# A change to a kernel

A Trainium2 kernel in raw Bass. Each change is traced through the code before it is run; then its result is given, and at the end why.

## The inputs

From the reference program:

~~~python
D_MODEL = 1024
BATCH = 1
SEQ = 256
DEPTH = 1
CTX_LEN = 256
GRID_W = 64
GLA_HEADS = 4
GLA_DK = 128
GLA_DV = 256
GLA_RANK = 16
GLA_TAU = 16.0
GLA_CHUNK = 64
GLA_QK = GLA_HEADS * GLA_DK
GLA_V = GLA_HEADS * GLA_DV
RET_HEADS = 4
RET_DK = 128
RET_DV = 256
RET_CHUNK = 128
RET_QK = RET_HEADS * RET_DK
RET_V = RET_HEADS * RET_DV
ROPE_BASE = 10000.0
N_GROUPS = 4
EXPERTS_PER_GROUP = 8
N_EXPERTS = N_GROUPS * EXPERTS_PER_GROUP
TOP_K = 2
EXPERT_FF = 256
MOE_BLOCK = 128
NORM_EPS = 1e-6
IN_SPLITS = (GLA_QK, GLA_QK, GLA_V, GLA_V, GLA_RANK, GLA_RANK,
             RET_QK, RET_QK, RET_V, RET_V, D_MODEL, D_MODEL)
IN_WIDTH = sum(IN_SPLITS)
HEAD_DIM = 64
ROPE_THETA = 10000.0
EPS = 1e-6
ATTN_SCALE = HEAD_DIM ** -0.5
Q_BLOCK = 128
DSA_HEADS = 8
DSA_Q_RANK = 256
DSA_KV_RANK = 128
IDX_HEADS = 8
IDX_DIM = 64
IDX_SCALE = IDX_HEADS ** -0.5 * IDX_DIM ** -0.5
DSA_TOPK_MAX = 256
NSA_HEADS = 8
NSA_KV_HEADS = 2
NSA_GROUP = NSA_HEADS // NSA_KV_HEADS
CMP_BLOCK = 32
def setup_inputs(seed=0):
    out = dict(first_inputs(seed))
    for name, value in second_inputs(seed + 1).items():
        if name != "x":
            out[name + "_2"] = value
    return out
def setup_inputs(seed=0):
    import zlib
    import numpy as np
    out = dict(_drawn_inputs(seed))
    spreads = {}
    factors = {'b_router_group': 8.0,
     'b_router_expert': 2.759,
     'norm1_g_2': 2.772,
     'dsa_cq_g_2': 3.261,
     'dsa_ckv_g_2': 8.0,
     'idx_k_ln_g_2': 3.867,
     'idx_k_ln_b_2': 4.706,
     'dsa_qn_g_2': 8.0,
     'dsa_kn_g_2': 8.0,
     'nsa_cmp_pe_2': 8.0,
     'nsa_qn_g_2': 8.0,
     'nsa_kn_g_2': 8.0,
     'norm2_g_2': 8.0,
     'mem_norm_g_2': 8.0,
     'xq_norm_g_2': 8.0,
     'xk_norm_g_2': 8.0,
     'norm3_g_2': 9.602}
    for name, (base, spread) in spreads.items():
        noise = np.random.default_rng([zlib.crc32(name.encode()), seed]).standard_normal(out[name].shape)
        drawn = base * np.exp(spread * noise) if base else spread * noise
        out[name] = __import__('jax').numpy.asarray(drawn.astype(out[name].dtype))
    for name, factor in factors.items():
        out[name] = (out[name] * factor).astype(out[name].dtype)
    return out
~~~

## The kernel

This version passes the check below. Parts that the changes do not touch are left out, as marked.

~~~python
import numpy as np
import concourse.bass as bass
from concourse import mybir
from contextlib import ExitStack
F32 = mybir.dt.float32
U32 = mybir.dt.uint32
ALU = mybir.AluOpType
ACT = mybir.ActivationFunctionType
AX = mybir.AxisListType
P = 128
L = 256
NT = L // P
D = 1024
KD = D // P
# ... lines 15 to 23 left out
HD = 64
# ... lines 25 to 35 left out
def const_layout():
    sizes = [("ident", P), ("perm", P), ("upper", P), ("ones", P), ("lower", P), ("after", P),
# ... lines 38 to 40 left out
    at, where = 0, {}
    for name, n in sizes:
        where[name] = (at, n)
        at += n
    return where, at
def constants():
    where, n = const_layout()
    c = np.zeros((P, n), np.float32)
    def put(name, a):
        at, m = where[name]
        c[:a.shape[0], at:at + m] = a.reshape(a.shape[0], m)
# ... lines 52 to 58 left out
    put("ones", np.ones((P, P)))
# ... lines 60 to 66 left out
    rel = t[None, None, :] - s.T[:, :, None]
# ... lines 68 to 71 left out
    put("qdec", np.broadcast_to(qdec[None], (P, 2, HEADS, L)))
    kdec = np.stack([np.exp((L - 1.0 - s.T)[:, :, None] * lgf), np.exp(s.T[:, :, None] * lgb)], 1) * DK ** -0.5
# ... lines 74 to 80 left out
    ang2 = s.T[:, :, None] * inv
# ... lines 82 to 88 left out
    put("cmask", np.where(end <= s.T[:, :, None], 0.0, -BIG))
    put("tie4", np.broadcast_to(4.0 - np.arange(4), (P, 4)))
    put("slots", np.broadcast_to(np.arange(64), (P, 64)))
    put("tie32", np.broadcast_to(32.0 - np.arange(32), (P, 32)))
    return c
class Count:
    def __init__(self):
        self.n = 0
    def one(self):
        self.n += 1
        return self.n
# ... lines 100 to 104 left out
def offsets(table):
    at, where = 0, {}
    for name, n in table:
        where[name] = (at, n)
        at += n
    return where, at
# ... lines 111 to 193 left out
def program(nc, stream, cdram, coldram, rowdram, biasdram, x, ctxt, cvec, wlr_d, wr_d, mem, wukv_d, out):
# ... lines 195 to 198 left out
    with st:
        def sb(name, shape):
            return st.enter_context(nc.sbuf_tensor(name, shape, F32))
        def sem(name):
            return st.enter_context(nc.semaphore(name))
        ring = sb("ring", [P, RING, TW])
        consts = sb("consts", [P, nconst])
        cols = sb("cols", [P, ncol])
        rows = sb("rows", [P, nrow])
        hTl = sb("hTl", [P, KD * L])
        hTc = sb("hTc", [P, KD * L])
        arena = sb("arena", [P, 26624])
        cv = sb("cv", [P, KD * 2])
        sc = sb("sc", [P, KD * 2])
        mod1 = sb("mod1", [P, 32])
        mod2 = sb("mod2", [P, 16])
        wr = sb("wr", [P, KD * 36])
        ss = sb("ss", [P, 4])
        ms = sb("ms", [P, 4])
        rt = sb("rt", [P, 4])
        rs = sb("rs", [P, 4])
        mid = sb("mid", [P, 2 * 12])
        stats = sb("stats", [P, 2 * 6])
        mv = sb("mv", [P, 8 * NT * 2])
        hv = sb("hv", [P, 16])
        hr = sb("hr", [P, 16])
        wukv = sb("wukv", [P, 128])
# ... lines 226 to 231 stand in the diff
        ssum = sb("ssum", [P, 2 * 8])
        top8 = sb("top8", [P, 16])
        def C(name):
            at, n = where[name]
            return consts[:, at:at + n]
        def col(name, k):
            return cols[:, colat[name][0] + k:colat[name][0] + k + 1]
# ... lines 239 to 242 left out
        def region(at, *dims):
            n = int(np.prod(dims))
            v = arena[:, at:at + n]
# ... lines 246 to 250 left out
        ident, ones = C("ident"), C("ones")
# ... lines 252 to 307 left out
        R = region(17920, NT, 36, HD)
        R2 = region(0, NT, 36, HD)
# ... lines 310 to 316 left out
        KC, VC = region(7616, 2, HD), region(7744, 2, HD)
        KCD = region(7872, 2, 2, HD)
        kcT = region(8128, 2, 16)
        VD = region(8192, NT, HD)
        wsc = region(8320, NT, H2)
        gates = region(8336, NT, H2, 3)
        kr = region(8384, 2, HD)
        tm = [region(8576, 512), region(9088, 512)]
        sqa, sqb = region(22528, NT, 16, HD), region(24576, NT, 5, HD)
# ... lines 326 to 334 left out
        OA = region(0, NT, D)
        oT2 = region(2048, KD, L)
        xn3 = region(4608, NT, D)
        hT3 = region(FA, KD, L)
        qx, qxT = region(22528, NT, 512), region(23552, XH, L)
        xP = [region(24576, 512), region(25088, 512)]
        xPT = [region(25600, 512), region(26112, 512)]
        qsq = region(2048, NT * XH, XD)
# ... lines 343 to 350 stand in the diff
        acc = bank[4:8]
        tile_loaded = [sem(f"tile_loaded{k}") for k in range(RING)]
        tables_in, consts_in, x_in, out_done = sem("tables_in"), sem("consts_in"), sem("x_in"), sem("out_done")
        cv_in, cols_in, small_in = sem("cv_in"), sem("cols_in"), sem("small_in")
        rows_in, reload_in, bias_in, nfin_in = sem("rows_in"), sem("reload_in"), sem("bias_in"), sem("nfin_in")
        sum_ready, sum_taken = sem("sum_ready"), sem("sum_taken")
        ada_ready, rows_ready, adaT_ready, mod_ready = sem("ada_ready"), sem("rows_ready"), sem("adaT_ready"), sem("mod_ready")
        sc_ready = sem("sc_ready")
        squares, means, roots, normed = sem("squares"), sem("means"), sem("roots"), sem("normed")
        lr_ones, rows_zero = sem("lr_ones"), sem("rows_zero")
        la_ready, ctxk_ready = sem("la_ready"), sem("ctxk_ready")
        factors, scores, scores_taken, values, values_taken = (
            sem("factors"), sem("scores"), sem("scores_taken"), sem("values"), sem("values_taken"))
        head_var, head_root, og_ready = sem("head_var"), sem("head_root"), sem("og_ready")
        gbc_ready, mod2_ready, y_done, res_done = sem("gbc_ready"), sem("mod2_ready"), sem("y_done"), sem("res_done")
        rt_sub, rt_exp, rt_dv, rt_ev = sem("rt_sub"), sem("rt_exp"), sem("rt_dv"), sem("rt_ev")
        oh_ready, over_ready, acc_open = sem("oh_ready"), sem("over_ready"), sem("acc_open")
        class Round:
            def __init__(self, tag):
                self.g_done, self.u_done = sem(tag + "gates_done"), sem(tag + "ups_done")
                self.xg_ready, self.xg_taken = sem(tag + "gathered"), sem(tag + "gathered_taken")
                self.t_ready, self.t_taken = sem(tag + "turned"), sem(tag + "turned_taken")
                self.y_ready, self.y_taken = sem(tag + "downs_done"), sem(tag + "downs_taken")
                self.p_ready, self.pw_ready = sem(tag + "places"), sem(tag + "weighted")
                self.sil_ready, self.hid_ready = sem(tag + "silus"), sem(tag + "hidden")
                self.added = sem(tag + "added")
        main, more = Round("moe_"), Round("more_")
        main.ahead, more.ahead = 0, 1
        moved = sem("moved")
        more_loaded = [sem(f"more_loaded{k}") for k in range(RING)]
        moe_done, x2_ready = sem("moe_done"), sem("x2_ready")
        mem_in = sem("mem_in")
        head_ms, head_rt = sem("head_ms"), sem("head_rt")
        heads_ready, cT_ready, bl_ready = sem("heads_ready"), sem("cT_ready"), sem("bl_ready")
        idx_q_ready, pool_step = sem("idx_q_ready"), sem("pool_step")
        kc_ready, gates_ready = sem("kc_ready"), sem("gates_ready")
        idx_ready, idx_relu, idx_taken = sem("idx_ready"), sem("idx_relu"), sem("idx_taken")
        cs_ready, cs_sub, cs_exp = sem("cs_ready"), sem("cs_sub"), sem("cs_exp")
        s_ready, s_max, probs, pt_ready, pt_taken, av_done = (
            sem("s_ready"), sem("s_max"), sem("probs"), sem("pt_ready"), sem("pt_taken"), sem("av_done"))
# ... lines 391 to 397 stand in the diff
        @block.sync
        def _(sp):
            def load(t):
                if t >= RING:
                    kind, n = FREED[t - RING]
                    sp.wait_ge({"sum": sum_ready, "ada": ada_ready, "g": main.g_done, "u": main.u_done,
# ... lines 404 to 437 left out
        def _(pool):
# ... lines 439 to 448 left out
            turns = Count()
            for i in range(NT):
                src, dst = R[:, i, 16:24, :], R2[:, i, 16:24, :]
                cb = C("cos2")[:, 32 * i:32 * i + 32].unsqueeze(1).broadcast_to([P, H2, 32])
                sb_ = C("sin2")[:, 32 * i:32 * i + 32].unsqueeze(1).broadcast_to([P, H2, 32])
                x1, x2 = src[:, :, 0:32], src[:, :, 32:64]
                for half, (u, v, op) in enumerate(((x1, x2, ALU.subtract), (x2, x1, ALU.add))):
                    pool.tensor_tensor(pt1, u, cb, ALU.mult).then_inc(pool_step, 1)
                    turns.one()
                    pool.tensor_tensor(pt2, v, sb_, ALU.mult).then_inc(pool_step, 1)
                    pool.wait_ge(pool_step, turns.one())
# ... lines 460 to 489 stand in the diff
            act.dma_start(consts[:, 0:7 * P], cdram[:, 0:7 * P]).then_inc(tables_in, 16)
            act.dma_start(cv[:, :], cvec).then_inc(cv_in, 16)
            act.dma_start(cols[:, :], coldram).then_inc(cols_in, 16)
            act.dma_start(xr[:, 2:4, :], x.rearrange("b (i p) d -> p (b i) d", p=P)).then_inc(x_in, 16)
            act.dma_start(xr[:, 0:2, :], ctxt.rearrange("b (i p) d -> p (b i) d", p=P)).then_inc(x_in, 16)
            act.dma_start(wlr[0:33, :], wlr_d).then_inc(small_in, 16)
            act.dma_start(wr[:, :], wr_d).then_inc(small_in, 16)
            act.dma_start(wukv[:, :], wukv_d).then_inc(small_in, 16)
            taken = Count()
# ... lines 499 to 502 left out
            def copy(name, dst, func=ACT.Copy, scale=1.0, two=256):
                b = take(name)
                act.activation(dst, b[:, :].rearrange("p (a b) -> p a b", b=two), func, scale=scale).then_inc(sum_taken, 1)
                taken.one()
            def turn_scaled(name, dst, k, gain):
                b = take(name)
                for n in range(2):
                    act.activation(dst[:, 2 * k + n, :], b[:, 256 * n:256 * n + 256], ACT.Copy,
                                   scale=col(gain, 2 * k + n)).then_inc((act_step, sum_taken)[n], 1)
                step.one()
                taken.one()
# ... lines 514 to 523 stand in the diff
            act.activation(rt[:, 0:2], ms[:, 0:2], ACT.Sqrt).then_inc(roots, 1)
            act.wait_ge(cols_in, 16)
            for k in range(4):
                turn_scaled(f"mt{k}", mT2, k, "mem_norm")
            act.wait_ge(x_in, 32)
            act.wait_ge(normed, 2)
            row_squares(xr, 4)
            act.wait_ge(means, 2)
            act.activation(rt[:, 0:4], ms[:, 0:4], ACT.Sqrt).then_inc(roots, 1)
# ... lines 533 to 538 left out
            act.activation(hrt[:, 0:8], hms[:, 0:8], ACT.Sqrt).then_inc(head_rt, 1)
# ... lines 540 to 563 left out
            for n in range(8):
# ... lines 565 to 572 left out
                act.activation(spt[:, n % 2, :], spt[:, n % 2, :], ACT.Exp, scale=-1.0).then_inc(act_step, 1)
# ... lines 574 to 581 left out
            for d in range(2):
                for s in range(2):
                    b = take(f"e{d}{s}")
                    act.activation(kd_g[:, d, s, :], b[:, :], ACT.Exp, scale=-1.0 / TAU).then_inc(sum_taken, 1)
# ... lines 586 to 600 left out
            def decays(h):
# ... lines 602 to 615 left out
                for d in range(2):
                    for i in range(2):
                        act.activation(f[:, d, 128 * i:128 * i + 128], B[:, d, 128 * i:128 * i + 128], ACT.Exp,
                                       scale=-1.0 / TAU, bias=m[:, 0, d, i:i + 1]).then_inc(act_step, 1)
                        step.one()
                        act.activation(f[:, d, 256 + 128 * i:384 + 128 * i], B[:, d, 128 * i:128 * i + 128], ACT.Exp,
                                       scale=1.0 / TAU, bias=m[:, 1, d, i:i + 1]).then_inc(act_step, 1)
                        step.one()
                    act.activation(f[:, d, 512:768], B[:, d, :], ACT.Exp, scale=-1.0 / TAU).then_inc(act_step, 1)
                    step.one()
                    far, near = (128, 0) if d == 0 else (0, 128)
                    act.activation(f[:, d, 768:896], B[:, d, far:far + 128], ACT.Exp,
                                   scale=-1.0 / TAU, bias=m[:, 0, d, 2:3]).then_inc(act_step, 1)
                    step.one()
                    last = act.activation(f[:, d, 896:1024], B[:, d, near:near + 128], ACT.Exp,
# ... lines 631 to 641 left out
            for i in range(8):
                if i >= 2:
                    act.wait_ge(values_taken, i - 1)
                copy(f"gate{i}", gate[i % 2], func=ACT.Silu)
# ... lines 646 to 649 left out
                copy(f"m{i}", mT[:, 2 * i:2 * i + 2, :], func=ACT.Sigmoid)
                if i >= 4:
                    act.wait_ge(rows_zero, 2)
                    b = take(f"ad{i - 4}")
                    for g in range(4):
                        act.activation(ada2[32 * g:32 * g + 1, TC * (i - 4):TC * (i - 4) + TC], b[32 * g:32 * g + 1, 0:TC],
                                       ACT.Copy).then_inc((act_step, sum_taken)[g == 3], 1)
# ... lines 657 to 662 stand in the diff
            for name in ("g1a", "g1b", "mod2"):
                b = take(name)
                if name == "mod2":
                    src = b[:, :].rearrange("p (s n g r) -> p s g n r", s=2, n=2, g=4)[:, :, :, :, 0]
                    dst = mod2[:, :].rearrange("p (s g n) -> p s g n", s=2, g=4)
                    for q in range(2):
                        act.activation(dst[:, q, :, :], src[:, q, :, :], ACT.Copy).then_inc((act_step, sum_taken)[q], 1)
# ... lines 670 to 694 left out
                        act.wait_ge(y_done, n - 1)
                    copy(f"{br}{j}", tmp[n % 2].rearrange("p (a b) -> p a b", a=2))
                    n += 1
            for j in range(4):
                if j < 2:
                    act.wait_ge(y_done, 7 + j)
                else:
# ... lines 702 to 707 stand in the diff
            act.activation(rt[:, 0:2], ms[:, 0:2], ACT.Sqrt).then_inc(roots, 1)
            act.wait_ge(mod2_ready, 1)
            for k in range(4):
                b = take(f"h2{k}")
                act.activation(h2T[:, 2 * k, :], b[:, 0:256], ACT.Identity, bias=mod2[:, 2 * k:2 * k + 1],
                               scale=mod2[:, 8 + 2 * k:9 + 2 * k]).then_inc(act_step, 1)
                step.one()
                act.activation(h2T[:, 2 * k + 1, :], b[:, 256:512], ACT.Identity, bias=mod2[:, 2 * k + 1:2 * k + 2],
                               scale=mod2[:, 9 + 2 * k:10 + 2 * k]).then_inc(sum_taken, 1)
                taken.one()
# ... lines 718 to 723 stand in the diff
            act.activation(r2[6], r2[5], ACT.Exp).then_inc(rt_ev, 1)
            b = take("rank")
            act.activation(rank, b[:, 0:192].rearrange("p (a b) -> p a b", a=3), ACT.Copy).then_inc(sum_taken, 1)
            taken.one()
            assert taken.n == MOE_SUMS
            def experts(R, r):
                def gathered(half, n):
                    act.wait_ge(R.xg_ready, n)
                    for q in range(4):
                        k = 4 * half + q
                        ins = act.activation(xgs[:, k, :], bank[1 + half][:, 128 * q:128 * q + 128], ACT.Identity,
                                             bias=mod2[:, k:k + 1], scale=mod2[:, 8 + k:9 + k])
                        if q == 3:
                            ins.then_inc(R.xg_taken, 1)
                gathered(0, r * (2 * PAIRS + 2) + 1)
                gathered(1, r * (2 * PAIRS + 2) + 2)
                with act.Fori(0, PAIRS) as i:
                    act.wait_ge(R.u_done, r * PAIRS + (i + (1 + R.ahead)))
                    act.wait_ge(R.hid_ready, r * (PAIRS + 1) + (i + 1))
                    act.activation(sil, bank[0][:, 0:FF], ACT.Silu).then_inc(R.sil_ready, 1)
                    gathered(0, r * (2 * PAIRS + 2) + (i * 2 + 3))
# ... lines 745 to 750 stand in the diff
            with act.If(over > 0):
                with act.Fori(0, L // CAP - 1) as r:
                    experts(more, r)
            def squares_as_ready(ready, first, per_tile):
                for i in range(NT):
# ... lines 756 to 761 stand in the diff
            squares_as_ready(x2_ready, 0, 1)
            act.wait_ge(means, 5)
            act.activation(rt[:, 0:2], ms[:, 0:2], ACT.Sqrt).then_inc(roots, 1)
            for k in range(4):
                turn_scaled(f"p{k}", h1T, k, "norm1")
            for j in range(7):
                copy(f"pj{j}", p2[:, :, TC * j:TC * j + TC])
                if j == 2:
                    act.wait_ge(head_ms, 2)
                    act.activation(hrt[:, 42:48], hms[:, 42:48], ACT.Sqrt).then_inc(head_rt, 1)
                if j == 5:
                    act.wait_ge(head_ms, 3)
                    act.activation(hrt[:, 0:16], hms[:, 0:16], ACT.Sqrt).then_inc(head_rt, 1)
            act.wait_ge(sum_taken, taken.n)
            act.activation(gates, p2[:, :, 1736:1760].rearrange("p i (h c) -> p i h c", c=3), ACT.Sigmoid).then_inc(gates_ready, 1)
# ... lines 777 to 786 left out
            for name, at in (("qd", 0), ("qi", 16)):
                for j in range(NT):
                    copy(f"{name}{j}", R[:, j, at:at + 8, :], two=HD)
                if name == "qd":
                    act.wait_ge(head_ms, 4)
                    act.activation(hrt[:, 32:40], hms[:, 32:40], ACT.Sqrt).then_inc(head_rt, 1)
            b = take("kvd")
            bv = b[:, 0:256].rearrange("p (i c) -> p i c", i=NT)
            act.activation(R[:, :, 24, :], bv[:, :, 0:HD], ACT.Copy).then_inc(act_step, 1)
            step.one()
            act.activation(VD, bv[:, :, HD:2 * HD], ACT.Copy).then_inc(sum_taken, 1)
            taken.one()
            act.wait_ge(head_ms, 5)
            act.activation(hrt[:, 16:32], hms[:, 16:32], ACT.Sqrt).then_inc(act_step, 1)
            step.one()
            act.activation(hrt[:, 40:42], hms[:, 40:42], ACT.Sqrt).then_inc(head_rt, 1)
            for kv, dst in (("ck", KC), ("cv", VC)):
                for g in range(2):
                    b = take(f"{kv}{g}")
                    act.activation(dst[0:NCMP, g, :], b[0:NCMP, 0:HD], ACT.Copy).then_inc(sum_taken, 1)
# ... lines 807 to 810 left out
            act.activation(hrt[0:NCMP, 48:50], hms[0:NCMP, 48:50], ACT.Sqrt).then_inc(head_rt, 1)
            for n in TURNS[6:]:
                copy(f"hT{n}", RTs[n // 4][:, 2 * n % 8:2 * n % 8 + 2, :])
            b = take("kcT")
            act.activation(kcT[:, :, 0:NCMP], b[:, 0:32].rearrange("p (g n) -> p g n", g=2)[:, :, 0:NCMP],
                           ACT.Copy).then_inc(sum_taken, 1)
            taken.one()
            for h in range(H2):
                act.wait_ge(idx_ready, h + 1)
# ... lines 820 to 825 stand in the diff
                b = take(f"cp{n}")
                act.activation(PCT[0:NCMP, 4 * n:4 * n + 4, :], b[0:NCMP, :].rearrange("p (a b) -> p a b", a=4),
                               ACT.Copy).then_inc(sum_taken, 1)
                taken.one()
            for j in range(NT):
                b = take(f"co{j}")
                act.activation(tm[j], b[:, :], ACT.Copy).then_inc(sum_taken, 1)
                taken.one()
            for n in range(3 * H2 + 3):
                if n < 3 * H2:
                    act.wait_ge(s_max, n + 1)
                    g, hh = divmod(n, 4)
                    if hh == 0 and g >= 2:
                        act.wait_ge(o_taken, g)
                    sm = ssum[:, 8 * (g % 2):8 * (g % 2) + 8].rearrange("p (i h) -> p i h", i=NT)
                    for i, (a, z) in enumerate(((0, 128), (128, 384))):
                        act.activation(sS[n % 3][:, a:z], sS[n % 3][:, a:z], ACT.Exp,
# ... lines 843 to 851 left out
                if m >= 4 and m % 4 == 1 or m == 3 * H2:
                    g = (m - 4) // 4 if m < 3 * H2 else 5
                    act.wait_ge(av_done, 4 * g + 4)
                    if g == 0:
                        act.wait_ge(o_taken, 0 + 1)
                    elif g >= 2:
                        act.wait_ge(o_taken, g)
                    act.activation(tm[g % 2], bank[g % 2][:, :], ACT.Copy).then_inc(o_read, 1)
            for k in range(4):
                copy(f"aT{k}", oT2[:, 2 * k:2 * k + 2, :])
            for j in range(4):
                if j < 2:
                    act.wait_ge(o_taken, 6 + j)
# ... lines 865 to 870 stand in the diff
            act.activation(rt[:, 0:2], ms[:, 0:2], ACT.Sqrt).then_inc(roots, 1)
            for k in range(4):
                turn_scaled(f"q2{k}", hT3, k, "norm2")
            for j in range(2):
                copy(f"xq{j}", qx[:, :, TC * j:TC * j + TC])
            act.wait_ge(head_ms, 7)
# ... lines 877 to 882 stand in the diff
                    for i in range(NT):
                        act.activation(xP[n % 2][:, 256 * i:256 * i + 256], bank[4 + n % 2][:, 256 * i:256 * i + 256], ACT.Exp,
                                       scale=XD ** -0.5, bias=smx[:, 2 * n + i:2 * n + i + 1],
                                       accum_out=ssum[:, 4 * i + n:4 * i + n + 1]).then_inc((act_step, probs)[i], 1)
                    step.one()
                m = n - 1
# ... lines 889 to 893 left out
            for k in range(2):
                act.wait_ge(av_done, 3 * H2 + 2 * k + 2)
                act.activation(tm[k], bank[k][:, :], ACT.Copy).then_inc(o_read, 1)
            for k in range(2):
                copy(f"oxT{k}", oxT[:, 2 * k:2 * k + 2, :])
            act.wait_ge(ox_ready, 2)
            for n in range(4):
# ... lines 901 to 906 stand in the diff
            act.activation(rt[:, 0:2], ms[:, 0:2], ACT.Sqrt).then_inc(roots, 1)
            for k in range(4):
                turn_scaled(f"q3{k}", hT3, k, "norm3")
            for j in range(16):
                copy(f"ff{j}", ffh[:, 2 * j:2 * j + 2, :], func=ACT.Relu)
            assert taken.n == len(SUMS)
        @block.tensor
        def _(pe):
            t = Count()
            done = Count()
# ... lines 917 to 949 left out
            pe.wait_ge(tables_in, 16)
            scv = sc[:, :].rearrange("p (k c) -> p k c", c=2)
            def modulation(out_bank, at, m):
                w = [tile() for _ in range(4)]
                for k in range(KD):
                    for g in range(4):
                        mm = pe.matmul(out_bank[32 * g:32 * g + m, at:at + TC], scv[:, k, 0:m], w[g][:, k, :],
# ... lines 957 to 1013 left out
            for d in range(2):
                for s in range(2):
# ... lines 1016 to 1020 left out
                    if cross:
                        mm = pe.matmul(b[:, :], ones, la[:, other, d, :], start=False, stop=True)
# ... lines 1023 to 1149 left out
            pe.matmul(b[:, 64:96], ones, oh[:, 0, :], start=True, stop=False)
            pe.matmul(b[:, 64:96], before, oh[:, 1, :], start=False, stop=True)
            pe.matmul(b[:, 128:160], ones, oh[:, 0, :], start=True, stop=False)
            pe.matmul(b[:, 128:160], ones, oh[:, 1, :], start=False, stop=True)
# ... lines 1154 to 1263 left out
            for kv, name in enumerate(("ck", "cv")):
                tile()
                w = ring[:, (t.n - 1) % RING, :].rearrange("p (l e) -> p l e", l=32)
                for g in range(2):
                    b = fresh(f"{name}{g}")
                    r = slice(64 * g, 64 * g + 64)
                    for l in range(32):
                        mm = pe.matmul(b[0:NCMP, 0:HD], BL[r, kv, l, :], w[r, l, :], start=(l == 0), stop=(l == 31))
                    mm.then_inc(sum_ready, 1)
            for n in TURNS:
                if n == 4:
                    pe.wait_ge(idx_q_ready, 1)
# ... lines 1276 to 1300 left out
            for par in range(2):
                r = slice(64 * par, 64 * par + 64)
                for j in range(NT):
                    for hh in range(4):
                        h = 2 * hh + par
                        at = 64 * j + 16 * hh
                        mm = pe.matmul(bank[6 + par][:, at:at + NCMP], RT(4 + h // 2)[r, 128 * j:128 * j + 128],
# ... lines 1308 to 1318 left out
            for j in range(NT):
                b = fresh(f"co{j}")
                for h in range(H2):
                    mm = pe.matmul(b[:, HD * h:HD * h + HD], PCT[0:NCMP, H2 * j + h, :], VC[0:NCMP, h // 4, :],
                                   start=True, stop=True)
                mm.then_inc(sum_ready, 1)
            def head(n):
                kind, h = divmod(n, H2)
                if kind < 2:
                    g = h // 4
                    at = KV0 + 256 * (kind + 1) + 128 + HD * g
                    return 4 + h // 2, 13 + 2 * kind + g, h % 2, lambda k: p2[:, k, at:at + HD]
                return h // 2, 12, h % 2, lambda k: VD[:, k, :]
            pe.wait_ge(sum_taken, NO["co1"] + 1)
            for n in range(3 * H2 + 3):
# ... lines 1334 to 1349 left out
                if m >= 0:
# ... lines 1351 to 1356 left out
                    T = pT[m % 3]
                    mm = pe.matmul(b[:, HD * hh:HD * hh + HD], T[:, 0:128], v(0), start=True, stop=True)
                    pe.matmul(b[:, 256 + HD * hh:256 + HD * hh + HD], T[:, 128:256], v(0), start=True, stop=False)
                    mm = pe.matmul(b[:, 256 + HD * hh:256 + HD * hh + HD], T[:, 256:384], v(1), start=False, stop=True)
                    mm.then_inc(av_done, 1)
            pe.wait_ge(o_taken, 7)
            for k in range(4):
                turn(f"aT{k}", OA, k)
# ... lines 1365 to 1437 left out
        def _(dve):
            step = Count()
            def W(ins):
                ins.then_inc(dve_step, 1)
                dve.wait_ge(dve_step, step.one())
            def root_means(n, when, many):
# ... lines 1444 to 1446 left out
                dve.reciprocal(rs[:, 0:many], rt[:, 0:many]).then_inc(dve_step, 1)
# ... lines 1448 to 1462 left out
            W(dve.reciprocal(hms[:, 0:8], hrt[:, 0:8]))
            dve.tensor_tensor(k8, k8, hms[:, 0:8].unsqueeze(2).broadcast_to([P, 8, XD]), ALU.mult).then_inc(kx_ready, 1)
# ... lines 1465 to 1467 left out
            bias1 = cols[:, 0:16].unsqueeze(2).broadcast_to([P, 16, 2])
# ... lines 1469 to 1475 left out
            dve.scalar_tensor_tensor(m1[:, 8:16, :], m1[:, 8:16, :], 1.0,
                                     cols_of("norm_mix").unsqueeze(2).broadcast_to([P, 8, 2]),
# ... lines 1478 to 1492 left out
            for d in range(2):
                for s in range(2):
                    dve.tensor_tensor(kd_r[:, d, s, :].rearrange("p (h k) -> p h k", h=HEADS),
                                      rkc[:, s, :].rearrange("p (h k) -> p h k", h=HEADS),
                                      kdec[:, d, s, :].unsqueeze(2).broadcast_to([P, HEADS, DK]),
                                      ALU.mult).then_inc(ctxk_ready, 1)
            def gla_factors(h):
                dve.wait_ge(sum_taken, NO[f"fac{h}"] + 1)
                F = fac[h % 2].rearrange("p (d s) -> p d s", d=2)
                q2 = gq[:, h, :].unsqueeze(1).broadcast_to([P, 2, L])
                k2 = gk[:, h, :].unsqueeze(1).broadcast_to([P, 2, L])
                for at, m in ((0, q2), (256, k2), (512, q2)):
                    dve.tensor_tensor(F[:, :, at:at + 256], F[:, :, at:at + 256], m, ALU.mult).then_inc(dve_step, 1)
# ... lines 1506 to 1516 left out
            def ret_factors(i):
# ... lines 1518 to 1520 left out
                cs = C("cosf").unsqueeze(1).broadcast_to([P, 2, L])
                sn = C("sinf").unsqueeze(1).broadcast_to([P, 2, L])
# ... lines 1523 to 1582 left out
            dve.reciprocal(hv[:, :], hr[:, :]).then_inc(dve_step, 1)
# ... lines 1584 to 1614 left out
            for j in range(4):
                dve.wait_ge(sum_taken, NO[f"wo{j}"] + 1)
                tv = tmp[n % 2].rearrange("p (a b) -> p a b", a=2)
                dve.tensor_tensor(tv, tv, g1bc[:, 256 * j:256 * j + 256].unsqueeze(1).broadcast_to([P, 2, 256]),
# ... lines 1619 to 1628 left out
            def S(ins):
                return ins.then_inc(dve_step, 1)
            def b2(v, n):
                return v.unsqueeze(2).broadcast_to([P, NT, n])
            dve.wait_ge(rows_in, 16)
            S(dve.tensor_tensor(lg, lg, row("router_b").unsqueeze(1).broadcast_to([P, NT, 36]), ALU.add))
# ... lines 1635 to 1641 left out
            S(dve.tensor_tensor(sel, sel, C("tie4").unsqueeze(1).broadcast_to([P, NT, 4]), ALU.mult))
# ... lines 1643 to 1649 left out
            for j in range(NT):
                S(dve.tensor_tensor(e1[:, j, :].rearrange("p (g e) -> p g e", g=4),
                                    lg[:, j, 4:36].rearrange("p (g e) -> p g e", g=4),
                                    sel[:, j, :].unsqueeze(2).broadcast_to([P, 4, 8]), ALU.add))
                step.one()
            dve.wait_ge(dve_step, step.n)
            def first_max(oh, vmax):
# ... lines 1657 to 1660 left out
                S(dve.tensor_tensor(oh, oh, C("tie32").unsqueeze(1).broadcast_to([P, NT, 32]), ALU.mult))
# ... lines 1662 to 1678 left out
            S(dve.reciprocal(r2[9], r2[8]))
# ... lines 1680 to 1693 left out
            slots = C("slots").unsqueeze(1).broadcast_to([P, 2, CAP])
            def experts(R, r, first):
                def per_expert(v, j, e):
                    return v[:, j, bass.ds(e, 2)].unsqueeze(2).broadcast_to([P, 2, CAP])
                def places(e, n):
                    for j in range(NT):
                        ins = dve.tensor_tensor(Pm[:, j, :].rearrange("p (e c) -> p e c", e=2), per_expert(pos, j, e),
                                                slots, ALU.is_equal)
                        if j == 1:
                            ins.then_inc(R.p_ready, 1)
# ... lines 1704 to 1710 left out
                places(0, r * (PAIRS + 1) + 1)
# ... lines 1712 to 1714 left out
                with dve.Fori(0, PAIRS) as i:
                    for j in range(NT):
                        ins = dve.tensor_tensor(Pw[:, j, :].rearrange("p (e c) -> p e c", e=2),
                                                Pm[:, j, :].rearrange("p (e c) -> p e c", e=2), per_expert(cw, j, i * 2),
                                                ALU.mult)
                    ins.then_inc(R.pw_ready, 1)
                    dve.wait_ge(R.pw_ready, r * PAIRS + (i + 1))
                    dve.wait_ge(R.xg_taken, r * (2 * PAIRS + 2) + (i * 2 + 2))
                    places(i * 2 + 2, r * (PAIRS + 1) + (i + 2))
# ... lines 1724 to 1782 left out
            W(dve.reciprocal(hms[:, 42:48], hrt[:, 42:48]))
            S(dve.tensor_tensor(cq[:, :, 0:256], p2[:, :, 0:256], m4[:, :, 0:1].broadcast_to([P, NT, 256]), ALU.mult))
            step.one()
            dve.wait_ge(dve_step, step.n)
            dve.tensor_tensor(cq[:, :, 256:384], p2[:, :, 256:384], m4[:, :, 1:2].broadcast_to([P, NT, 128]),
# ... lines 1788 to 1795 left out
            def rotate(src, dsts, cos, sin, parts, nh):
                a = t1[0:parts, 0:32 * nh].rearrange("p (h e) -> p h e", e=32)
                b = t2[0:parts, 0:32 * nh].rearrange("p (h e) -> p h e", e=32)
                cb = cos[0:parts].unsqueeze(1).broadcast_to([parts, nh, 32])
                sb_ = sin[0:parts].unsqueeze(1).broadcast_to([parts, nh, 32])
                x1, x2 = src[:, :, 0:32], src[:, :, 32:64]
                for half, (u, v, op) in enumerate(((x1, x2, ALU.subtract), (x2, x1, ALU.add))):
# ... lines 1803 to 1805 left out
                    for dst in dsts:
                        W(dve.tensor_tensor(dst[:, :, 32 * half:32 * half + 32], a, b, op))
# ... lines 1808 to 1814 left out
            def head_squares(a, z, st2, sq, at):
# ... lines 1816 to 1820 left out
                for i in range(NT):
                    S(dve.tensor_reduce(hms[:, at + n * i:at + n * i + n], sq[:, i, 0:n, :], AX.X, ALU.add))
                    step.one()
                dve.wait_ge(dve_step, step.n)
            def head_norm(a, z, st2, at, gains):
                n = len(range(a, z, st2))
                for i in range(NT):
                    hs = R[:, i, a:z:st2, :]
                    S(dve.tensor_tensor(hs, hs, hms[:, at + n * i:at + n * i + n].unsqueeze(2).broadcast_to([P, n, HD]), ALU.mult))
                    step.one()
                dve.wait_ge(dve_step, step.n)
                for i in range(NT):
                    for a2, z2, gain in gains:
                        hs = R[:, i, a2:z2:st2, :]
                        S(dve.tensor_tensor(hs, hs, row(gain).unsqueeze(1).broadcast_to([P, len(range(a2, z2, st2)), HD]),
# ... lines 1836 to 1841 left out
            dve.tensor_scalar(hms[:, 0:16], hms[:, 0:16], 1.0 / HD, EPS, ALU.mult, ALU.add).then_inc(head_ms, 1)
            rotate_heads(34, 36, doubled=True)
            dve.wait_ge(head_rt, 3)
            W(dve.reciprocal(hms[:, 0:16], hrt[:, 0:16]))
            W(dve.tensor_scalar(hms[:, 0:16], hms[:, 0:16], HD ** -0.5, None, ALU.mult))
# ... lines 1847 to 1851 left out
            for kv in range(2):
                kv16 = kbT[:, kv, :].rearrange("p (m l) -> p l m", l=16)
                for a in range(2):
                    dve.tensor_tensor(BL[:, kv, 16 * a:16 * a + 16, :], kv16[:, :, a:a + NCMP],
                                      pe_cols[:, kv, 16 * a:16 * a + 16].unsqueeze(2).broadcast_to([P, 16, NCMP]),
                                      ALU.add).then_inc(bl_ready, 1)
            for br in range(2):
                at = KV0 + 256 * (br + 1)
                W(dve.tensor_copy(R[:, :, 26 + 4 * br:30 + 4 * br:2, :],
                                  p2[:, :, at:at + 128].rearrange("p i (g e) -> p i g e", g=2)))
            head_squares(26, 34, 2, sqb, 32)
            dve.tensor_scalar(hms[:, 32:40], hms[:, 32:40], 1.0 / HD, EPS, ALU.mult, ALU.add).then_inc(head_ms, 1)
# ... lines 1864 to 1866 left out
            W(dve.reciprocal(hms[:, 32:40], hrt[:, 32:40]))
# ... lines 1868 to 1872 left out
            W(dve.tensor_scalar(hms[:, 16:32], hms[:, 16:32], 1.0 / HD, EPS, ALU.mult, ALU.add))
            dve.tensor_scalar(hms[:, 40:42], hms[:, 40:42], 1.0 / HD, EPS, ALU.mult, ALU.add).then_inc(head_ms, 1)
            dve.wait_ge(head_rt, 5)
            S(dve.reciprocal(hms[:, 40:42], hrt[:, 40:42]))
            step.one()
            W(dve.reciprocal(hms[:, 16:32], hrt[:, 16:32]))
            W(dve.tensor_scalar(hms[:, 16:32], hms[:, 16:32], HD ** -0.5, None, ALU.mult))
# ... lines 1880 to 1888 left out
            dve.tensor_scalar(hms[0:NCMP, 48:50], hms[0:NCMP, 48:50], 1.0 / HD, EPS, ALU.mult, ALU.add).then_inc(head_ms, 1)
            dve.wait_ge(head_rt, 6)
            W(dve.reciprocal(hms[0:NCMP, 48:50], hrt[0:NCMP, 48:50]))
            W(dve.tensor_tensor(KC[0:NCMP], KC[0:NCMP], hms[0:NCMP, 48:50].unsqueeze(2).broadcast_to([NCMP, 2, HD]), ALU.mult))
            W(dve.tensor_tensor(KC[0:NCMP], KC[0:NCMP],
                                row("kn_cmp")[0:NCMP].unsqueeze(1).broadcast_to([NCMP, 2, HD]), ALU.mult))
# ... lines 1895 to 1897 left out
            for h in range(H2):
                dve.wait_ge(idx_relu, h + 1)
                for i, (a, z) in enumerate(((0, 128), (128, 384))):
                    w = wsc[:, i, h:h + 1]
                    if h == 0:
                        ins = dve.tensor_scalar(iacc[:, a:z], rel[0][:, a:z], w, None, ALU.mult)
                    else:
                        ins = dve.scalar_tensor_tensor(iacc[:, a:z], rel[h % 2][:, a:z], w, iacc[:, a:z], ALU.mult, ALU.add)
                    if i == 0:
                        S(ins)
                        step.one()
                    else:
                        ins.then_inc(idx_taken, 1)
# ... lines 1911 to 1916 left out
            for par in range(2):
                for i in range(NT):
                    at = 8 * par + 4 * i
                    W(dve.tensor_tensor(c16[:, at:at + 4, :],
                                        bank[6 + par][:, 64 * i:64 * i + 64].rearrange("p (h n) -> p h n", n=16)[:, :, 0:NCMP],
                                        cm[:, i, :].unsqueeze(1).broadcast_to([P, 4, NCMP]), ALU.add))
            W(dve.tensor_reduce(cmx, c16, AX.X, ALU.max))
            W(dve.tensor_scalar(cmx, cmx, -BIG / 10, None, ALU.max))
            dve.tensor_tensor(c16, c16, cmx.unsqueeze(2).broadcast_to([P, 16, NCMP]), ALU.subtract).then_inc(cs_sub, 1)
# ... lines 1926 to 1928 left out
            W(dve.reciprocal(crs, crs))
            dve.wait_ge(gates_ready, 1)
            c4 = crs.rearrange("p (a i h) -> p a i h", a=2, i=NT)
            for par in range(2):
                W(dve.tensor_tensor(c4[:, par, :, :], c4[:, par, :, :], gates[:, :, par:8:2, 0], ALU.mult))
            for i in range(NT):
                dve.wait_ge(sum_taken, NO[f"co{i}"] + 1)
                for par in range(2):
                    W(dve.tensor_tensor(OA[:, i, 512:1024].rearrange("p (h a e) -> p a h e", a=2, e=HD)[:, par, :, :],
                                        tm[i].rearrange("p (h a e) -> p a h e", a=2, e=HD)[:, par, :, :],
                                        c4[:, par, i, :].unsqueeze(2).broadcast_to([P, 4, HD]), ALU.mult))
# ... lines 1940 to 1952 stand in the diff
                    dve.wait_ge(pt_ready, n - 2)
                mask = C("causal") if n < 2 * H2 else ibias
                S(dve.tensor_tensor(sS[n % 3], bank[4 + n % 2][:, 0:384], mask, ALU.add))
                step.one()
                if n < 2 * H2:
                    i = n % NT
# ... lines 1959 to 1969 left out
                    S(dve.match_replace(iacc[:, a:z], top8[:, 8 * i:8 * i + 8], iacc[:, a:z], -3e38))
                    step.one()
                if n == 2 * H2 - 1:
                    dve.wait_ge(dve_step, step.n)
                    W(dve.tensor_scalar(ibias, iacc, -2e38, -BIG, ALU.is_gt, ALU.mult))
                    W(dve.tensor_tensor(ibias, ibias, C("causal"), ALU.add))
# ... lines 1976 to 1981 stand in the diff
                dve.wait_ge(sum_taken, NO[f"ao{j}"] + 1)
                hs = hlat[:, :, 256 * j:256 * j + 256]
                dve.tensor_tensor(hs, hs, tm[j % 2].rearrange("p (a b) -> p a b", a=2), ALU.add).then_inc(x1_done, 1)
            root_means(6, 14, 2)
            for i in range(NT):
                dve.tensor_scalar(xn3[:, i, :], hlat[:, i, :], rs[:, i:i + 1], None, ALU.mult).then_inc(normed, 1)
# ... lines 1988 to 1993 left out
            W(dve.reciprocal(hms[:, 0:8], hrt[:, 0:8]))
            dve.tensor_tensor(q8, q8, hms[:, 0:8].unsqueeze(2).broadcast_to([P, 8, XD]), ALU.mult).then_inc(qx_ready, 1)
# ... lines 1996 to 2002 left out
            W(dve.reciprocal(ssum[:, 0:8], ssum[:, 0:8]))
            rx = ssum[:, 0:8].rearrange("p (i h) -> p h i", i=NT)
            for k in range(2):
                dve.wait_ge(o_read, 6 + k + 1)
                dve.tensor_tensor(ox[:, :, 256 * k:256 * k + 256].rearrange("p i (h e) -> p h i e", h=2),
                                  tm[k].rearrange("p (h i e) -> p h i e", h=2, i=2),
                                  rx[:, 2 * k:2 * k + 2, :].unsqueeze(3).broadcast_to([P, 2, 2, XD]),
                                  ALU.mult).then_inc(ox_ready, 1)
            for n in range(4):
# ... lines 2012 to 2014 left out
                dve.tensor_tensor(hs, hs, tm[n % 2], ALU.add).then_inc(x1_done, 1)
# ... lines 2016 to 2027 left out
def column_tile(w, at, width=TC):
    t = np.zeros((P, KD, TC), w.dtype)
    t[:, :, :width] = w[:, at:at + width].reshape(KD, P, width).transpose(1, 0, 2)
    return t.reshape(P, TW)
def row_tile(w, at):
    return w[at:at + 256].reshape(2, P, 1024).transpose(1, 0, 2).reshape(P, TW)
def stream_of(a):
# ... lines 2035 to 2063 left out
    for kv in range(2):
        w = a["w_nsa_cmp_2"][0, kv].transpose(1, 0, 2).reshape(HD, TW)
# ... lines 2066 to 2074 left out
def layouts(a):
    def cl(v):
        return np.asarray(v).reshape(-1, P).T
    ba = a["b_ada"][0]
    cols = np.concatenate([cl(ba[0:1024]), cl(ba[1024:2048]), cl(a["norm_mix"][0]), cl(ba[3072:4096]),
# ... lines 2080 to 2083 left out
                           np.concatenate([a["nsa_cmp_pe_2"][0].transpose(2, 0, 1).reshape(HD, 64)] * 2, 0)], 1)
# ... lines 2085 to 2110 left out
~~~

## The check

Each version is built for the chip and then run in the instruction-level simulator with its race detector on. The run must end, and the outputs must be finite and agree with the reference within bounds. A version can fail by a data race, a semaphore race, a deadlock, NaN or inf, wrong values, a read of memory that it has not written, or a refusal by the build. The simulator fills memory that was never written with NaN and refuses most reads of bytes that still belong to an earlier tile. The race detector takes semaphore waits and drains, with what follows from them, as order. Queue order serves between TensorE's matmuls and transposes, except in the row-tile case below; on another engine it does not order a compute instruction's write after an earlier compute instruction's read, whatever the distance. It also counts as data races, when nothing orders them, two engines on one PSUM bank and 32-partition quadrant, reads included; two matmuls from different row tiles of one tiling mode into one bank and quadrant; and two Pool instructions in which different Q7 cores both read or both write the same 16 partitions, the cores being counted from each operand's start partition. A wait on an engine's compute instruction covers its earlier compute instructions. Most reads of SBUF or PSUM bytes last written under another tensor's name are refused, padding included.

## Change 1, to the kernel above

~~~diff
--- before.py
+++ after.py
@@ -226,6 +226,7 @@
         memkv = sb("memkv", [P, 2048])
         over_i = st.enter_context(nc.sbuf_tensor("over_i", [P, 1], mybir.dt.int32))
         over_f = sb("over_f", [P, 1])
+        warm = sb("warm", [P, 16])
         hms = sb("hms", [P, 64])
         hrt = sb("hrt", [P, 64])
         smx = sb("smx", [P, 4 * 2])
@@ -343,8 +344,6 @@
         ox = region(0, NT, 512)
         oxT = region(1024, XH, L)
         ffh = region(LC, 32, L)
-        def group_sums(g):
-            return ssum[:, 8 * (g % 2):8 * (g % 2) + 8].rearrange("p (i h) -> p i h", i=NT)
         bank = [st.enter_context(nc.psum_tensor(f"bank{k}", [P, 512], F32)) for k in range(8)]
         X, Y = bank[4], bank[5]
         O = [bank[6], bank[7]]
@@ -391,7 +390,6 @@
         o_read, o_taken, x1_done = sem("o_read"), sem("o_taken"), sem("x1_done")
         kx_ready, qx_ready, ox_ready = sem("kx_ready"), sem("qx_ready"), sem("ox_ready")
         tile0_done = sem("tile0_done")
-        weights_ready = sem("weights_ready")
         ff_ready, ffo_done, x_final = sem("ff_ready"), sem("ffo_done"), sem("x_final")
         act_step, dve_step = sem("act_step"), sem("dve_step")
         block = st.enter_context(nc.Block())
@@ -460,30 +458,6 @@
                     pool.tensor_tensor(dst[:, :, 32 * half:32 * half + 32], pt1, pt2, op).then_inc(pool_step, 1)
                     pool.wait_ge(pool_step, turns.one())
             pool.memset(over_f[:, :], 0.0).then_inc(idx_q_ready, 1)
-            for g in range(6):
-                pool.wait_ge(weights_ready, g + 1)
-                T = tm[g % 2].rearrange("p (i h e) -> p i h e", i=NT, h=4)
-                r = group_sums(g)
-                at = (512 if g < 4 else 0) + HD * 4 * (g % 2)
-                places = [OA[:, i, at:at + 256].rearrange("p (h e) -> p h e", h=4) for i in range(NT)]
-                for i in range(NT):
-                    rb = r[:, i, :].unsqueeze(2).broadcast_to([P, 4, HD])
-                    dst = T[:, i, :, :] if g < 4 else places[i]
-                    ins = pool.tensor_tensor(dst, T[:, i, :, :], rb, ALU.mult)
-                    if g >= 4 and i == 1:
-                        ins.then_inc(o_taken, 1)
-                    else:
-                        ins.then_inc(pool_step, 1)
-                        turns.one()
-                pool.wait_ge(pool_step, turns.n)
-                if g < 4:
-                    for i in range(NT):
-                        ins = pool.tensor_tensor(places[i], places[i], T[:, i, :, :], ALU.add)
-                        if i == 1:
-                            ins.then_inc(o_taken, 1)
-                        else:
-                            ins.then_inc(pool_step, 1)
-                            turns.one()
         @block.scalar
         def _(act):
             step = Count()
@@ -514,10 +488,15 @@
             act.wait_ge(cv_in, 16)
             act.activation(sc[:, :], cv[:, :], ACT.Silu).then_inc(sc_ready, 1)
             sq = Count()
+            loads = Count()
+            def preload(func):
+                n = loads.one() - 1
+                act.activation(warm[:, n:n + 1], cv[:, 0:1], func)
             def row_squares(src, n, junk=junk):
                 for i in range(n):
                     act.activation(junk, src[:, i, :], ACT.Square, accum_out=ss[:, i:i + 1]).then_inc(squares, 1)
                     act.wait_ge(squares, sq.one())
+            preload(ACT.Sqrt)
             act.wait_ge(mem_in, 16)
             row_squares(memx, 2)
             act.wait_ge(means, 1)
@@ -657,6 +636,7 @@
                     for _ in range(3):
                         step.one()
                     taken.one()
+            preload(ACT.Sqrt)
             act.wait_ge(head_var, 1)
             act.activation(hr[:, :], hv[:, :], ACT.Sqrt).then_inc(head_root, 1)
             gbc_used = 0
@@ -702,6 +682,7 @@
                     act.wait_ge(res_done, j - 1)
                 copy(f"wo{j}", tmp[n % 2].rearrange("p (a b) -> p a b", a=2))
                 n += 1
+            preload(ACT.Sqrt)
             act.wait_ge(res_done, 4)
             row_squares(hlat, 2)
             act.wait_ge(means, 3)
@@ -718,6 +699,7 @@
             b = take("rt")
             act.activation(lg, b[:, 0:128].rearrange("p (a b) -> p a b", a=2)[:, :, 0:36], ACT.Copy).then_inc(sum_taken, 1)
             taken.one()
+            preload(ACT.Exp)
             act.wait_ge(rt_sub, 1)
             act.activation(ge, ge, ACT.Exp).then_inc(rt_exp, 1)
             act.wait_ge(rt_dv, 1)
@@ -745,6 +727,7 @@
                     act.wait_ge(R.t_ready, r * PAIRS + (i + 1))
                     act.activation(hT_PT, bank[3][:, :], ACT.Copy).then_inc(R.t_taken, 1)
                     gathered(1, r * (2 * PAIRS + 2) + (i * 2 + 4))
+            preload(ACT.Silu)
             experts(main, 0)
             act.wait_ge(over_ready, 1)
             over = act.value_load(over_i[0:1, 0:1], min_val=0, max_val=1)
@@ -756,6 +739,7 @@
                     act.wait_ge(ready, first + per_tile * (i + 1))
                     act.activation(junk, hlat[:, i, :], ACT.Square, accum_out=ss[:, i:i + 1]).then_inc(squares, 1)
                     act.wait_ge(squares, sq.one())
+            preload(ACT.Sqrt)
             squares_as_ready(moe_done, 0, 2)
             act.wait_ge(means, 4)
             act.activation(rt[:, 0:2], ms[:, 0:2], ACT.Sqrt).then_inc(roots, 1)
@@ -820,6 +804,7 @@
                 if h >= 2:
                     act.wait_ge(idx_taken, h - 1)
                 act.activation(rel[h % 2], bank[4 + h % 2][:, 0:384], ACT.Relu).then_inc(idx_relu, 1)
+            preload(ACT.Exp)
             act.wait_ge(cs_sub, 1)
             act.activation(cS, cS, ACT.Exp).then_inc(cs_exp, 1)
             for n in range(4):
@@ -865,6 +850,7 @@
                 else:
                     act.wait_ge(x1_done, j - 1)
                 copy(f"ao{j}", tm[j % 2].rearrange("p (a b) -> p a b", a=2))
+            preload(ACT.Sqrt)
             act.wait_ge(x1_done, 4)
             row_squares(hlat, 2)
             act.wait_ge(means, 6)
@@ -877,6 +863,7 @@
             act.activation(hrt[:, 0:8], hms[:, 0:8], ACT.Sqrt).then_inc(head_rt, 1)
             for k in range(2):
                 copy(f"xqT{k}", qxT[:, 2 * k:2 * k + 2, :], scale=col("xq_g", 0))
+            preload(ACT.Exp)
             for n in range(XH + 1):
                 if n < XH:
                     act.wait_ge(s_max, 3 * H2 + n + 1)
@@ -901,6 +888,7 @@
                 if n >= 2:
                     act.wait_ge(x1_done, 4 + n - 1)
                 copy(f"xp{n // 2}{n % 2}", tm[n % 2].rearrange("p (a b) -> p a b", a=2))
+            preload(ACT.Sqrt)
             act.wait_ge(x1_done, 8)
             row_squares(hlat, 2)
             act.wait_ge(means, 7)
@@ -1940,13 +1928,25 @@
             dve.memset(ss[:, 3:4], 0.0).then_inc(o_taken, 1)
             def finish(g):
                 dve.wait_ge(o_read, g + 1)
-                r = group_sums(g)
+                T = tm[g % 2].rearrange("p (i h e) -> p i h e", i=NT, h=4)
+                r = ssum[:, 8 * (g % 2):8 * (g % 2) + 8].rearrange("p (i h) -> p i h", i=NT)
+                W(dve.reciprocal(r, r))
+                h0 = 4 * (g % 2)
                 if g < 4:
-                    h0 = 4 * (g % 2)
-                    W(dve.reciprocal(r, r))
-                    dve.tensor_tensor(r, r, gates[:, :, h0:h0 + 4, 1 + g // 2], ALU.mult).then_inc(weights_ready, 1)
-                else:
-                    dve.reciprocal(r, r).then_inc(weights_ready, 1)
+                    W(dve.tensor_tensor(r, r, gates[:, :, h0:h0 + 4, 1 + g // 2], ALU.mult))
+                at = (512 if g < 4 else 0) + HD * h0
+                for i in range(NT):
+                    o = OA[:, i, at:at + 256].rearrange("p (h e) -> p h e", h=4)
+                    rb = r[:, i, :].unsqueeze(2).broadcast_to([P, 4, HD])
+                    if g < 4:
+                        W(dve.tensor_tensor(T[:, i, :, :], T[:, i, :, :], rb, ALU.mult))
+                        ins = dve.tensor_tensor(o, o, T[:, i, :, :], ALU.add)
+                    else:
+                        ins = dve.tensor_tensor(o, T[:, i, :, :], rb, ALU.mult)
+                    if i == 0:
+                        W(ins)
+                    else:
+                        ins.then_inc(o_taken, 1)
             for n in range(3 * H2):
                 dve.wait_ge(s_ready, n + 1)
                 if n >= 3:
@@ -1976,6 +1976,7 @@
                 if n >= 8 and n % 4 == 0:
                     finish(n // 4 - 2)
             finish(4)
+            dve.wait_ge(o_taken, 6)
             finish(5)
             n = 0
             for j in range(4):
~~~

### Trace

1. The hunks in order.
 - `warm = sb("warm", [P, 16])` adds 64 bytes per partition.
 - `group_sums` and `weights_ready` are removed.
 - Pool loses its six-group loop over `tm`, `ssum` and `OA`, with its `o_taken` and `pool_step` increments.
 - ACT gains `loads` and `preload(func)`, an activation from `cv[:, 0:1]` into `warm[:, n:n + 1]` with no semaphore.
 - ACT calls it with Sqrt (before `mem_in`), Sqrt (`head_var`), Sqrt (`res_done`), Exp (`rt_sub`), Silu (experts), Sqrt (`moe_done`), Exp (`cs_sub`), Sqrt (`x1_done` 4), Exp (memory attention) and Sqrt (`x1_done` 8).
 - DVE's `finish(g)` now multiplies and adds into `OA` itself and increments `o_taken`.
 - `dve.wait_ge(o_taken, 6)` stands between `finish(4)` and `finish(5)`.

2. Extent of `warm`. There are ten calls and none is inside a printed loop: `preload(ACT.Silu)` precedes `experts(main, 0)`, outside its `Fori`. The columns are 0 to 9 of 16, each written once. No printed line reads `warm`, so an unsignalled write there has no overlapping partner.

3. First read of `cv`. Could a preload read it too early? `act.dma_start(cv[:, :], cvec).then_inc(cv_in, 16)` fills it, and `act.wait_ge(cv_in, 16)` precedes both the Silu into `sc` and the first preload. The full 16 is waited for, so the bytes have landed. No printed line writes `cv` again.

4. Counts on ACT. `preload` touches neither `step`, `taken` nor `sq`, and increments nothing. The asserts on `taken.n` and later waits on `act_step` keep their numbers.

5. Values of the preloads. `cv` is the raw conditioning input: `act.activation(sc[:, :], cv[:, :], ACT.Silu)` makes the activated copy elsewhere and leaves `cv` as loaded. Column 0 holds one value for each of 128 partitions. Can one be negative? Nothing printed squares, clamps or offsets it. The inputs' `factors` and `spreads` tables do not name a conditioning vector, and the draw itself is left out. A vector drawn about zero has roughly half of 128 entries below zero. `preload(ACT.Sqrt)` has scale 1 and no bias, so it computes the square root of those entries directly. A negative argument has no real root and yields NaN in `warm[:, 0]`. By contrast, the kernel's other roots act on means and variances with an epsilon added, such as `1.0 / HD, EPS, ALU.mult, ALU.add`. Exp and Silu of the same column are finite.

6. Does that NaN reach an output? No reader of `warm` is printed, so the numbers written to `out` are not altered by it. The check, however, names NaN or inf as a failure in itself, besides asking for finite outputs. The first preload executes near the start of ACT's stream, before any other new line matters. The finding stays open only on the sign of the input and on whether an unread NaN counts.

7. Is the DVE count for `o_taken` right? `dve.memset(ss[:, 3:4], 0.0).then_inc(o_taken, 1)` makes 1. Each `finish(g)` increments once, at `i == 1`, so `finish(0)` gives 2, `finish(2)` gives 4, `finish(4)` gives 6 and `finish(5)` gives 7. PE's `pe.wait_ge(o_taken, 7)` is met by the last. ACT's `o_taken >= g` means `finish(g - 2)` is complete, which frees the same `tm` slot and the same half of `ssum`. The later `6 + j` frees `tm[0]` at 6 and `tm[1]` at 7. The counts agree.

8. Can DVE and ACT now deadlock? ACT's loop has 27 trips and a branch for `m == 3 * H2` = 24, so `m` lags `n` by 2. `o_read` 1 comes at m = 5, n = 7. DVE runs `finish(0)` at the end of n = 8, after the scores of that trip. ACT at n = 8 waits `s_max` 9 and then `o_taken` 2. The first is given in DVE's trip 8 and the second by `finish(0)`, whose `o_read` 1 came from ACT's trip 7.
 In the middle, ACT at n = 16 wants `o_taken` 4 from `finish(2)`, which needs `o_read` 3 from m = 13, n = 15. ACT's wait there is `o_taken` 2, already met.
 At the end, m = 24 wants `o_taken` 5 from `finish(3)`, run at DVE's n = 20. `finish(4)` needs `o_read` 5 from m = 21, n = 23. No cycle appears.

9. Order within `finish`. `W(dve.reciprocal(r, r))` waits for itself, the gate multiply is also in `W`, and so is the multiply into `T`. The add then reads a settled `T`. For i = 0 the add is in `W`. For i = 1 it increments `o_taken`.
 Is the unsignalled-to-DVE add of `finish(0)` safe before `finish(2)` reads the same `OA[:, 1, 512:768]`? Every `W` after it waits on a later DVE instruction, and a wait covers earlier ones; `finish(1)` contains several. It closes. For g = 4 and 5 the products go to columns 0:256 and 256:512, which are disjoint.

10. Data arriving in `finish`. `tm` is written by ACT's copy with `o_read`, and `ssum` by earlier ACT Exps, so `dve.wait_ge(o_read, g + 1)` covers both. `OA` columns 512:1024 were seeded by DVE under `W`. `OA` at 0 overlays `R2`, whose Pool rotation ends in `idx_q_ready`, waited on by PE before turn 4. Those turns feed the scores that DVE has already read. This closes as far as printed.

11. Could `o_taken` be a semaphore race? All increments are now DVE's, and successive ones are separated by `W` waits. The added wait at 6 orders `finish(4)`'s increment before `finish(5)`'s. It is met by DVE's own completed instruction and cannot block.

12. Operands. `T[:, i, :, :]`, `rb` and `o` are all [128, 4, 64] in SBUF, starting at partition 0, so no start quadrants differ. No PSUM operand is added. The [128, 1] activation is legal on ACT. Pool keeps `pool.memset(over_f...)` with `idx_q_ready`, and no printed wait needs the removed `pool_step` increments.

13. Weighing. The transfer from Pool to DVE closes on `W`, `o_read` and `o_taken` alike. The remaining fault is the root taken of the raw column `cv[:, 0:1]`, met first of all the new instructions and independent of scheduling. It turns on a negative entry among 128 unactivated conditioning values, which is very likely for a drawn vector. The forecast is a NaN on the way, in `warm`. The doubt is that no output depends on it.

Verdict before the run: it produces NaN or inf (chance of passing: 30 in 100).

### Result

The version was refused by the build.

~~~text
AssertionError: Valid range for Sqrt on the Scalar Engine is [0.0, 3.32306998946229e35], got -2.4424558
~~~

## Trying a fix

Step 5 found the fault: `preload(ACT.Sqrt)` takes the root of raw `cv[:, 0:1]`, and -2.4424558 lies below the message's 0.0 limit. All ten calls share `preload`, so it needs a settled in-range source; column 15 of `warm`, set to 1.0, serves all without depending on inputs.

~~~diff
--- before.py
+++ after.py
@@ -391,4 +391,5 @@
         kx_ready, qx_ready, ox_ready = sem("kx_ready"), sem("qx_ready"), sem("ox_ready")
         tile0_done = sem("tile0_done")
+        warm_ready = sem("warm_ready")
         ff_ready, ffo_done, x_final = sem("ff_ready"), sem("ffo_done"), sem("x_final")
         act_step, dve_step = sem("act_step"), sem("dve_step")
@@ -490,7 +491,8 @@
             sq = Count()
             loads = Count()
+            act.wait_ge(warm_ready, 1)
             def preload(func):
                 n = loads.one() - 1
-                act.activation(warm[:, n:n + 1], cv[:, 0:1], func)
+                act.activation(warm[:, n:n + 1], warm[:, 15:16], func)
             def row_squares(src, n, junk=junk):
                 for i in range(n):
@@ -1426,4 +1428,5 @@
         def _(dve):
             step = Count()
+            dve.memset(warm[:, 15:16], 1.0).then_inc(warm_ready, 1)
             def W(ins):
                 ins.then_inc(dve_step, 1)
~~~

Sqrt, Exp and Silu of 1.0 are finite and in range. The DVE `memset` needs no earlier wait, so ACT's wait on `warm_ready` cannot close a cycle. Column 15 is not among the written columns 0 to 9, and no old count moves. `warm_ready` only replaces the removed `weights_ready`. The remaining risk is a second fault in the transfer to `finish` or in left-out lines. Chance of passing: 86 in 100.

The patched version passed the check.

The run confirms that the check accepts all ten preloads once their argument is 1.0, and that the move from Pool to DVE passes as written; the patched version was not run on a chip. The patch cures the fault for the check. It keeps every preload. ACT's first preload, and all that follows it on ACT, now also waits for one DVE `memset`, which has no wait in front of it.

## Why change 1 failed

The deciding rule comes from the printed message: a `Sqrt` on the Scalar Engine admits no negative argument. The message names no instruction; likely it is the first preload, before `act.wait_ge(mem_in, 16)`. Before the change, the printed roots read buffers of means and variances (`ms`, `hms`, `hv`), and the printed activation of `cv` was a Silu, which the check accepted on the same values.

On a chip. The check refuses this version, and what a chip would do with it is not shown here. The build refuses this version, so no program exists and nothing reaches a chip.

The trace in hindsight. Step 5 found the operand and the sign problem. It then went wrong at "A negative argument has no real root and yields NaN in `warm[:, 0]`", which assumed that the instruction would execute and store NaN. Step 6 built on that, leaving open only the sign of the input and whether an unread NaN counts, and step 13 forecast a NaN in `warm`.

Step 12 closed "The [128, 1] activation is legal on ACT" on shape and engine alone. It did not ask whether the function admits the argument's values. With the column passed to `ACT.Sqrt` six times, a domain check would be met before any NaN mattered.

The steps on `finish`, `o_taken` and the loop trips stand: `o_taken` ends at 7, and the patched version keeps that code and passes.

To carry over. For any activation, one that exists only to bring in a function included, check that its input values, after scale and bias, lie in the range that the function admits. A result that nothing reads does not excuse the argument, and an out-of-range `Sqrt` is refused by an assertion and not left to give NaN.
